# A change to a kernel

A Trainium2 kernel in raw Bass. Each change is traced through the code before it is run; then its result is given, and at the end why.

## The inputs

From the reference program:

~~~python
D_MODEL = 1024
BATCH = 1
SEQ = 512
DEPTH = 2
DEC_BATCH = 8
DEC_SEQ = 4
PAST_LEN = 2048
PAGE_SIZE = 128
N_EVEN = (DEPTH + 1) // 2
N_ODD = DEPTH // 2
HEAD_DIM = 64
A_HEADS = 8
A_KV_HEADS = 2
A_GROUP = A_HEADS // A_KV_HEADS
A_Q_W = A_HEADS * HEAD_DIM
A_KV_W = A_KV_HEADS * HEAD_DIM
WINDOW = 128
N_BUCKETS = 32
MAX_DISTANCE = 128
SG_GROUPS = 4
SG_GROUP_DIM = 128
SG_WIDTH = SG_GROUPS * SG_GROUP_DIM
CHUNK = 128
IN_EVEN = A_Q_W + 2 * A_KV_W + 2 * SG_WIDTH
MIX_EVEN = A_Q_W + SG_WIDTH
C_WIDTH = 512
CONV_WIDTH = 3
MLA_HEADS = 8
NOPE_DIM = 64
ROPE_DIM = 32
V_DIM = 64
Q_LORA = 768
KV_LORA = 256
ROPE_THETA = 10000.0
MLA_BLOCK = 128
IN_ODD = 3 * C_WIDTH + Q_LORA + KV_LORA + ROPE_DIM
MIX_ODD = C_WIDTH + MLA_HEADS * V_DIM
D_FF = 2816
EPS = 1e-6
NEG = -1e30
kernel_name = 'hybrid_swa_sgu_conv_mla_decoder_step'
~~~

The reference program's inputs, by name, type and shape:

~~~text
x_prompt: float32 [1, 512, 1024]
x_sample: float32 [8, 4, 1024]
cache_swa_k: float32 [1, 8, 128, 2, 64]
cache_swa_v: float32 [1, 8, 128, 2, 64]
state_conv: float32 [1, 8, 2, 512]
cache_mla_ckv: float32 [1, 160, 128, 256]
cache_mla_kpe: float32 [1, 160, 128, 32]
page_table: int32 [8, 16]
rel_bias: float32 [32, 8]
ffn1_norm: float32 [2, 1024]
ffn1_w_gate: float32 [2, 1024, 2816]
ffn1_w_up: float32 [2, 1024, 2816]
ffn1_w_down: float32 [2, 2816, 1024]
mix_norm: float32 [2, 1024]
ffn2_norm: float32 [2, 1024]
ffn2_w_gate: float32 [2, 1024, 2816]
ffn2_w_up: float32 [2, 1024, 2816]
ffn2_w_down: float32 [2, 2816, 1024]
even_w_in: float32 [1, 1024, 1792]
even_w_out: float32 [1, 1024, 1024]
attn_sinks: float32 [1, 8]
sgu_ln_g: float32 [1, 512]
sgu_ln_b: float32 [1, 512]
sgu_w: float32 [1, 4, 128, 128]
sgu_b: float32 [1, 4, 128]
odd_w_in: float32 [1, 1024, 2592]
odd_w_out: float32 [1, 1024, 1024]
conv_w: float32 [1, 3, 512]
mla_q_norm: float32 [1, 768]
mla_w_uq: float32 [1, 768, 768]
mla_kv_norm: float32 [1, 256]
mla_w_uk: float32 [1, 256, 8, 64]
mla_w_uv: float32 [1, 256, 8, 64]
final_norm: float32 [1024]
~~~

## The kernel

This version passes the check below. Parts that the changes do not touch are left out, as marked.

~~~python
from contextlib import ExitStack
import numpy as np
import concourse.bass as bass
from concourse import mybir
F32 = mybir.dt.float32
F32R = mybir.dt.float32r
I32 = mybir.dt.int32
ACT = mybir.ActivationFunctionType
ALU = mybir.AluOpType
AX = mybir.AxisListType.X
P = 128
D = 1024
SEQ = 512
DB, DS = 8, 4
NS = DB * DS
T = SEQ + NS
# ... lines 17 to 24 left out
HEADS = 8
# ... lines 26 to 28 left out
BLOCKS = SEQ // WIN
SGW = 512
SGT = SGW // P
CT = 4
Q_LORA = 768
QT = Q_LORA // P
KV_LORA = 256
KT = KV_LORA // P
NOPE, ROPE, VD = 64, 32, 64
QK = NOPE + ROPE
# ... lines 39 to 50 left out
ODD_IN = 3 * CT + QT + KT + 1
# ... lines 52 to 62 left out
def sumsq_steps(norm):
    return DT * (norm + 1) if norm < 5 else DT * (norm + 1) + QT + KT
def decoder_step(nc, d):
    ctx = ExitStack()
    with ctx:
# ... lines 68 to 99 left out
        ident = place("ident", [P, P])
# ... lines 101 to 158 left out
        w_uk_t = put("w_uk_t", [NOPE, HEADS, KV_LORA])
# ... lines 160 to 165 left out
        ckv = put("ckv", [P, KT, T])
        kpe = put("kpe", [P, T])
        conv_z = put("conv_z", [P, CT, SEQ + 2])
        conv_zs = put("conv_zs", [P, CT, DB, DS + 2])
        w_uk = put("w_uk", [P, KT, HEADS * NOPE])
        w_uv = put("w_uv", [P, KT, HEADS * VD])
# ... lines 172 to 174 left out
        kv_gain = put("kv_gain", [P, KT])
# ... lines 176 to 178 left out
        qa_new = put("qa_new", [P, KT, DB, NS])
        o_lat = put("o_lat", [P, KT, HEADS, NS])
# ... lines 181 to 187 left out
        qf = put("qf", [P, HEADS, T])
        kf = put("kf", [P, HEADS, SEQ])
        put = region(region_e, end_cq)
        v_mla = put("v_mla", [P, BLOCKS, HEADS * VD])
# ... lines 192 to 194 left out
        put = region(conv_z.manual_sbuf_range[0], conv_z.manual_sbuf_range[0] + size([P, CT, SEQ + 2]))
        pages += [put(f"page{s}", [P, KV_LORA + ROPE]) for s in range(6, 13)]
        put = region(gate.manual_sbuf_range[0], ident.manual_sbuf_range[0])
# ... lines 198 to 207 left out
        ckv_new = at("ckv_new", [DS, DB, KV_LORA], F32, w_uk_t.manual_sbuf_range[0])
        p_st = [at(f"p_st{s}", [P, PAGES, NS], F32, t.manual_sbuf_range[0]) for s, t in enumerate((cos, sin))]
        y = at("y", [P, DT, T], F32, region_e)
        ps = ctx.enter_context(nc.psum_tensor("ps", [P, 8, 512], F32))
        ps_flat = ps[:].rearrange("p b c -> p (b c)")
# ... lines 213 to 219 left out
        acc_read = sem("acc_read")
# ... lines 221 to 248 left out
        mix_done = sem("mix_done")
# ... lines 250 to 275 left out
        q_done = sem("q_done")
        kpe_done = sem("kpe_done")
        kf_ready = sem("kf_ready")
        kf_done = sem("kf_done")
        vm_ready = sem("vm_ready")
        vm_done = sem("vm_done")
        mla_scored = sem("mla_scored")
        mla_max = sem("mla_max")
        mla_exp = sem("mla_exp")
        mla_prob = sem("mla_prob")
        mla_turned = sem("mla_turned")
        mla_copied = sem("mla_copied")
        mla_out = sem("mla_out")
        qa_ready = sem("qa_ready")
        qa_done = sem("qa_done")
        new_turned = sem("new_turned")
        new_copied = sem("new_copied")
# ... lines 293 to 314 left out
        def swa_units(n):
            return sum(2 * len(swa_halves(b)) for b in range(n))
        FFNS = ((START["f0"], 0, 0), (START["f1"], 1, 2), (START["f2"], 2, 3), (START["f3"], 3, 5))
        S_EVEN, S_ODD = START["even"], START["odd"]
        EVEN_OUT, ODD_UQ = S_EVEN + EVEN_IN, S_ODD + ODD_IN
        ODD_OUT = ODD_UQ + HEADS
        LAST_G, LAST_U = S_EVEN + SGT, S_EVEN + 2 * SGT
        CQ0, CKV0, KPE = S_ODD + 3 * CT, S_ODD + 3 * CT + QT, S_ODD + 3 * CT + QT + KT
        EVEN_PIECES = BLOCKS + SGT + 1
        ODD_PIECES = CT + HEADS + 1
        SGU_PIECE, SWA_PIECE, SWA_S_PIECE = 0, SGT, SGT + BLOCKS
        CONV_PIECE, MLA_PIECE, MLA_S_PIECE = EVEN_PIECES, EVEN_PIECES + CT, EVEN_PIECES + CT + HEADS
        TURN_ORDER = [(j, i) for j in range(BLOCKS) for i in range(j, BLOCKS)]
        BY_LENGTH = list(reversed(range(BLOCKS)))
        EVEN_LOADS = 16 * (1 + 4 + 7 + 4)
        ODD_LOADS = 16 * (8 + CT)
        def panel_cols(n):
            return PANEL_K[n] * (QK if ODD_UQ <= n < ODD_OUT else P)
        def load_pages(eng, u):
            if u == 0 or u == 2:
                eng.wait_ge(table_landed, 16)
# ... lines 336 to 342 stand in the diff
            for g in range(UNIT * u, UNIT * (u + 1)):
                page = eng.value_load(table[0:1, g:g + 1], min_val=0, max_val=N_POOL - 1)
                eng.dma_start(pages[g % len(pages)][:], d["page_pool"][bass.ds(page, 1)].rearrange("a p c -> (a p) c"))\
                   .then_inc(pages_landed[u % UNIT_SLOTS], 16)
        block = ctx.enter_context(nc.Block())
        @block.sync
        def _(sp):
            def load_panel(n, slot, cols, src, first=False):
                if not first:
                    sp.wait_ge(w_lo_done, n - 1)
                sp.dma_start(raw[slot][:, 0:cols], src).then_inc(raw_landed[slot], 16)
            def load_ffn(start, gu, down, layer, first=False):
                for c in range(CHUNKS):
                    n0 = start + c * (2 * FT + DT)
                    i0 = 0
                    if first and c == 0:
                        for s in range(2):
                            load_panel(n0 + s, s, DT * P, gu[layer, 0, s], first=True)
                        i0 = 1
                    with sp.Fori(i0, FT) as i:
                        for s in range(2):
# ... lines 364 to 380 left out
            load_matrix(ODD_OUT, d["odd_out"], 0, 2)
# ... lines 382 to 384 left out
            load_matrix(ODD_OUT, d["odd_out"], 2)
# ... lines 386 to 395 left out
        def _(pe):
            def panel(n, slot, rhs_hi, rhs_lo, k, wait_input=None, m=P):
                pe.wait_ge(w_lo_done, n + 1)
                if not (isinstance(n, int) and n < 2):
                    pe.wait_ge(acc_read, n - 1)
# ... lines 401 to 437 left out
            def mixer_out(start, pieces):
                pe.wait_ge(mix_done, pieces)
# ... lines 440 to 444 left out
            def turn_g(tt):
# ... lines 446 to 451 left out
                for g in range(SGT):
                    last = pe.transpose(ps[0:rows, 4 + tt % 4, g * P:(g + 1) * P], pre[:, g, tt * P:tt * P + rows], ident[:])
# ... lines 454 to 469 left out
            def turn_v():
                pe.wait_ge(acc_read, EVEN_OUT)
                pe.wait_ge(mix_ready, SGU_PIECE + SGT)
                for n in range(BLOCKS):
                    pe.transpose(ps[:, 4, n * P:(n + 1) * P], pre[:, 13, n * P:(n + 1) * P], ident[:])
                for b in range(DB):
                    last = pe.transpose(ps[0:DS, 5 + b // 4, (b % 4) * P:(b % 4 + 1) * P],
                                        pre[:, 13, SEQ + b * DS:SEQ + (b + 1) * DS], ident[:])
                last.then_inc(v_turned, 1)
            def swa_score(n):
                if n == 0:
                    pe.wait_ge(acc_read, EVEN_OUT)
                k0 = swa_halves(n)[0]
                for h in range(HEADS):
# ... lines 484 to 486 left out
                    last = pe.matmul(ps_flat[:, h * 2 * WIN + k0 * WIN:(h + 1) * 2 * WIN],
# ... lines 488 to 491 left out
            def swa_values(n):
# ... lines 493 to 495 left out
                for kv in range(2):
                    pe.wait_ge(swa_prob, 2 * n + kv + 1)
                    for j in swa_halves(n):
                        if u >= 3:
                            pe.wait_ge(swa_copied, u - 2)
                        for hh in range(GROUP):
                            last = pe.transpose(ps[:, 4 + u % 3, hh * WIN:(hh + 1) * WIN],
                                                prob[n % 2][:, kv * GROUP + hh, j * WIN:(j + 1) * WIN], ident[:])
                        last.then_inc(swa_turned, 1)
                        u += 1
                if n:
                    pe.wait_ge(mix_done, SWA_PIECE + n)
# ... lines 508 to 515 left out
            def swa_sample_score():
# ... lines 517 to 519 left out
                for b in range(DB):
                    r = NS * (b % 4)
                    pe.matmul(ps[r:r + NS, b // 4, 0:WIN], q_bd[:, b, :], k_cache[:, b, :], start=True, stop=True)
                    last = pe.matmul(ps[r:r + NS, b // 4, WIN:WIN + DS], q_bd[:, b, :],
                                     pre[:, 12, SEQ + b * DS:SEQ + (b + 1) * DS], start=True, stop=True)
                last.then_inc(swa_scored, 1)
            def swa_sample_values():
                pe.wait_ge(swa_prob, 2 * BLOCKS + 1)
                pe.wait_ge(swa_copied, swa_units(BLOCKS))
                for g in range(2):
                    pe.transpose(ps[:, 4, g * P:(g + 1) * P], prob_s[:, g, 0:WIN], ident[:])
                    last = pe.transpose(ps[0:DS, 5, g * P:(g + 1) * P], prob_s[:, g, WIN:WIN + DS], ident[:])
                last.then_inc(swa_turned, 1)
                pe.wait_ge(swa_copied, swa_units(BLOCKS) + 2)
                pe.wait_ge(mix_done, SWA_PIECE + BLOCKS)
# ... lines 535 to 545 left out
                    n = S_EVEN + t
                    panel(n, n % 2, hx_hi, hx_lo, DT, split_input if t == 0 else None)
                    if t == 0:
                        stats(sumsq_steps(1))
                        pe.wait_ge(even_landed, EVEN_LOADS)
                    if SGT + 1 <= t <= SGT + 5:
                        turn_g(t - SGT - 1)
                swa_score(0)
                for g in range(SGT):
                    gate_matmul(g)
                turn_v()
                for n in range(BLOCKS):
                    if n + 1 < BLOCKS:
                        swa_score(n + 1)
                    else:
                        swa_sample_score()
                    swa_values(n)
                swa_sample_values()
                mixer_out(EVEN_OUT, EVEN_PIECES)
            def rotate(src, h):
                for a in range(2):
# ... lines 567 to 586 stand in the diff
                if h == 0:
                    pe.wait_ge(kf_done, HEADS + 1)
                    pe.wait_ge(q_done, HEADS)
                for k, i in enumerate(BY_LENGTH):
                    if h:
                        pe.wait_ge(mla_exp, BLOCKS * (h - 1) + k + 1)
                    pe.matmul(ps[:, i, 0:(i + 1) * P], qf[0:QK, h, i * P:(i + 1) * P], kf[0:QK, h, 0:(i + 1) * P],
                              start=True, stop=True).then_inc(mla_scored, 1)
            def mla_turn(h):
                if h:
                    pe.wait_ge(mla_copied, 3 * h)
                else:
                    pe.wait_ge(vm_done, BLOCKS)
                for k, i in enumerate(BY_LENGTH):
                    pe.wait_ge(mla_prob, BLOCKS * h + k + 1)
                    for j in range(i + 1):
                        s = TURN_ORDER.index((j, i))
                        last = pe.transpose(ps[:, 4 + s // 4, (s % 4) * P:(s % 4 + 1) * P], p_mla[:, i * (i + 1) // 2 + j, :], ident[:])
                last.then_inc(mla_turned, 1)
            def mla_values(h):
                if h >= 2:
                    pe.wait_ge(mix_done, MLA_PIECE + h - 1)
                r = VD * (h % 2)
                for j in range(BLOCKS):
                    s = TURN_ORDER.index((j, j))
                    pe.wait_ge(mla_copied, 3 * h + (s + BLOCKS - j - 1) // 4 + 1)
                    last = pe.matmul(ps[r:r + VD, 7, j * P:SEQ], v_mla[:, j, h * VD:(h + 1) * VD], p_mla_t[:, s:s + BLOCKS - j, :],
# ... lines 614 to 620 stand in the diff
                        pe.matmul(ps[0:QK, 4, (j * HEADS + h) * NS:(j * HEADS + h + 1) * NS], w_uk_t[:, h, j * QK:(j + 1) * QK], q_h,
                                  start=True, stop=True)
                    pe.matmul(ps[0:NOPE, 5, h * NS:(h + 1) * NS], w_uk_t[:, h, 2 * QK:KV_LORA], q_h, start=True, stop=True)
                    for c in range(KT):
# ... lines 625 to 645 stand in the diff
                    last = pe.transpose(ps[0:QK, 4 + g % 2, j * PAGE:(j + 1) * PAGE], pages[g % len(pages)][:, j * QK:(j + 1) * QK], ident[:])
                last.then_inc(page_turned, 1)
            def score_page(g):
                b, p = g // PAGES, g % PAGES
                r = NS * (b % 4)
                pe.wait_ge(keys_copied[g % 2], g // 2 + 1)
                if g == 0:
                    pe.wait_ge(mla_exp, BLOCKS * HEADS)
                if p == 0 and b >= 4:
                    pe.wait_ge(s_exp, b - 3)
                for j in range(3):
                    last = pe.matmul(ps_flat[r:r + NS, p * PAGE:(p + 1) * PAGE], qa[0:QK, j, b, :], keys_t[g % KT_SLOTS][:, j, :],
                                     start=(j == 0), stop=(j == 2))
# ... lines 659 to 664 stand in the diff
                for c in range(KT):
                    pe.matmul(new, qa_new[:, c, b, :], ckv[:, c, SEQ + b * DS:SEQ + (b + 1) * DS], start=(c == 0), stop=False)
                pe.matmul(new, qa[NOPE:QK, 2, b, :], kpe[NOPE:QK, SEQ + b * DS:SEQ + (b + 1) * DS], start=False, stop=True)\
                  .then_inc(s_new_ready, 1)
            def turn_probs(b):
                r = NS * (b % 4)
                pe.wait_ge(s_exp, b + 1)
                if b:
                    pe.wait_ge(s_copied, b)
                    pe.wait_ge(o_tok_done, b)
                if b == 5:
                    pe.wait_ge(o_lat_done, 1)
                one = ident[r:r + NS, r:r + NS]
                for p in range(PAGES):
                    pe.transpose(ps[:, 6, p * NS:(p + 1) * NS], p_s[r:r + NS, p * PAGE:(p + 1) * PAGE], one)
                pe.transpose(ps[0:DS, 7, KV_LORA + NS:KV_LORA + 2 * NS], p_s[r:r + NS, PAGES * PAGE:PAGES * PAGE + DS], one)\
                  .then_inc(s_turned, 1)
            def page_values(b):
                r = NS * (b % 4)
                pe.wait_ge(s_copied, b + 1)
                out = ps[r:r + NS, 7, 0:KV_LORA]
                for p in range(PAGES):
                    pe.matmul(out, p_st[b % 2][:, p, :], pages[(b * PAGES + p) % len(pages)][:, 0:KV_LORA], start=(p == 0), stop=False)
                pe.matmul(out, p_st2[:, b % 2, :], ckv_new[:, b, :], start=False, stop=True).then_inc(values_done, 1)
            def turn_latents(g):
                pe.wait_ge(o_tok_done, 4 * g + 4)
                for c in range(KT):
                    last = pe.transpose(ps[:, 6, c * P:(c + 1) * P], o_tok[:, c * P:(c + 1) * P], ident[:])
                last.then_inc(o_turned, 1)
            def sample():
                for b in range(DB + 1):
                    for p in range(PAGES):
                        g = b * PAGES + p
                        if b < DB:
# ... lines 699 to 704 stand in the diff
                            turn_probs(b - 1)
                        if b and p == AT_VALUES:
                            page_values(b - 1)
                        if b == 5 and p == 0:
                            turn_latents(0)
                turn_latents(1)
            def sample_out():
                pe.wait_ge(o_lat_done, 2)
                for h in range(HEADS):
                    r = VD * (h % 2)
                    for c in range(KT):
                        last = pe.matmul(ps[r:r + VD, 4, (h // 2) * NS:(h // 2 + 1) * NS], w_uv[:, c, h * VD:(h + 1) * VD], o_lat[:, c, h, :],
                                         start=(c == 0), stop=(c == KT - 1))
                last.then_inc(s_out, 1)
            def odd():
                def split_input(t):
                    pe.wait_ge(hx_done, 4 * DT + t + 1)
                for t in range(ODD_IN):
                    n = S_ODD + t
                    panel(n, n % 2, hx_hi, hx_lo, DT, split_input if t == 0 else None)
                    if t == 0:
                        stats(sumsq_steps(4))
                    if n == CKV0 + 1:
                        pe.wait_ge(rms_done, stat(4))
                        stats(DT * 5 + QT)
                for h in range(HEADS):
                    n = ODD_UQ + h
                    def split_cq(t):
                        pe.wait_ge(cq_done, t + 1)
                    panel(n, n % 2, cq_hi, cq_lo, QT, split_cq if h == 0 else None, m=QK)
                    if h == 0:
                        pe.wait_ge(rms_done, stat(4) + 1)
                        stats(DT * 5 + QT + KT)
                        pe.wait_ge(spare_landed, 48)
                        pe.wait_ge(acc_read, KPE + 1)
                        rotate(kpe, 0)
                    else:
                        pe.wait_ge(acc_read, n)
                        if h == 1:
                            pe.wait_ge(kpe_done, 1)
                        else:
# ... lines 746 to 758 stand in the diff
                    mla_turn(h)
# ... lines 760 to 767 stand in the diff
            by_distance()
            pe.wait_ge(consts_landed, CONSTS)
            ffn(*FFNS[0])
            even()
            ffn(*FFNS[1])
            ffn(*FFNS[2])
            odd()
            ffn(*FFNS[3])
            stats(sumsq_steps(6))
        @block.scalar
        def _(act):
            def split_hi(n, slot, cols):
                act.wait_ge(raw_landed[slot], 8 * (n - slot) + 16)
                if not (isinstance(n, int) and n < 2):
                    act.wait_ge(panel_done, n - 1)
                act.activation(w_hi[slot][:, 0:cols], raw[slot][:, 0:cols], ACT.Copy).then_inc(w_hi_done, 1)
            def split_next(n):
                if n + 2 < N_PANELS:
                    split_hi(n + 2, n % 2, panel_cols(n + 2))
            def root(k, terms):
# ... lines 788 to 792 left out
            def input_hi(norm, m):
                act.activation(tile_of(hx_hi, m), tile_of(x, m), ACT.Copy, scale=gains[:, norm, bass.ds(m, 1)])\
                   .then_inc(hx_hi_done, 1)
            def ffn(start, f, norm):
                for c in range(CHUNKS):
                    n0 = start + c * (2 * FT + DT)
                    h0 = (f * CHUNKS + c) * FT
                    def tile(i, cols):
                        split_hi(n0 + 2 * i + 2, n0 % 2, cols)
                        act.wait_ge(acc_read, n0 + 2 * i + 1)
# ... lines 803 to 805 left out
                        act.activation(tile_of(hid_hi, i), prod[:], ACT.Copy).then_inc(hid_hi_done, 1)
# ... lines 807 to 812 left out
                    def final_input(m):
                        if c == CHUNKS - 1 and norm + 1 < N_NORMS - 1:
                            act.wait_ge(acc_read, n1 + m + 1)
# ... lines 816 to 823 left out
            def mixer_out(start, norm):
                for m in range(DT):
                    split_next(start + m)
                    act.wait_ge(acc_read, start + m + 1)
                    input_hi(norm + 1, m)
            def mix_upper(out, src, ready, count):
                act.wait_ge(ready, count)
                act.activation(out, src, ACT.Copy).then_inc(mix_hi_done, 1)
# ... lines 832 to 840 left out
            def swa_copies(n):
# ... lines 842 to 844 left out
                for kv in range(2):
                    for j in swa_halves(n):
                        act.wait_ge(swa_turned, u + 1)
                        act.activation(prob_t[:, j, kv * GROUP:(kv + 1) * GROUP, :].rearrange("p h q -> p (h q)"), ps[:, 4 + u % 3, :], ACT.Copy)\
# ... lines 849 to 853 left out
            def even():
                for t in range(EVEN_IN):
# ... lines 856 to 859 left out
                    if t < 2 * SGT:
                        act.wait_ge(acc_read, n + 1)
# ... lines 862 to 870 left out
                act.activation(v_tok[:].rearrange("p n c -> p (n c)"), ps[:, 4, :], ACT.Copy).then_inc(v_tok_done, 1)
                act.activation(v_new[:].rearrange("p (a b) c -> p a (b c)", a=2), ps[0:DS, 5:7, :], ACT.Copy).then_inc(v_tok_done, 1)
# ... lines 873 to 883 left out
                act.activation(prob_st[:].rearrange("p g r -> p (g r)"), ps[:, 4, 0:2 * P], ACT.Copy).then_inc(swa_copied, 1)
                act.activation(prob_st2[:].rearrange("p g r -> p (g r)"), ps[0:DS, 5, 0:2 * P], ACT.Copy).then_inc(swa_copied, 1)
                act.wait_ge(swa_out, BLOCKS + 1)
                for kv in range(2):
                    r = kv * HD
                    last = act.activation(mix_hi[r:r + HD, 0:GROUP, SEQ:T].rearrange("p h (b t) -> p b h t", b=DB),
                                          ps[r:r + HD, 7, 0:DB * NS].rearrange("p (b g h t) -> p b g h t", b=DB, g=2, h=GROUP)[:, :, kv],
                                          ACT.Copy)
                last.then_inc(mix_hi_done, 1)
                mixer_out(EVEN_OUT, 1)
            def odd():
                for t in range(ODD_IN):
                    n = S_ODD + t
                    if t == 0:
                        root(stat(4), D)
                    split_next(n)
                    if t < 3 * CT and t % 3 == 2:
                        mix_upper(mix_hi[:, t // 3, :], prod[:], mix_ready, SGT + t // 3 + 1)
                    if CQ0 <= n < CKV0:
                        c = n - CQ0
                        act.wait_ge(acc_read, n + 1)
                        act.activation(cq_hi[:, c, :], (prod if c % 2 else silu)[:], ACT.Copy, scale=q_gain[:, c:c + 1]).then_inc(cq_hi_done, 1)
                    if n == KPE:
                        root(stat(4) + 1, Q_LORA)
                for h in range(HEADS):
                    split_next(ODD_UQ + h)
                    if h == 0:
                        root(stat(4) + 2, KV_LORA)
                    if h == 1:
                        act.wait_ge(kpe_done, 1)
                        for hh in range(HEADS):
# ... lines 915 to 925 stand in the diff
                        s = i * (i + 1) // 2
                        act.activation(p_mla[:, s:s + i + 1, :].rearrange("p j k -> p (j k)"), ps[:, i, 0:(i + 1) * P], ACT.Exp,
                                       bias=nmx[:, i:i + 1], scale=MLA_SCALE, accum_out=sm[:, i:i + 1]).then_inc(mla_exp, 1)
                values_of(0)
                values_of(1)
                exps(0)
                values_of(2)
                values_of(3)
                for h in range(HEADS):
                    act.wait_ge(mla_turned, h + 1)
                    if h:
                        act.wait_ge(mla_out, h)
                    for c in range(3):
                        n = min(4, len(TURN_ORDER) - 4 * c)
                        act.activation(p_mla_t[:, 4 * c:4 * c + n, :].rearrange("p s q -> p (s q)"), ps[:, 4 + c, 0:n * P], ACT.Copy)\
                           .then_inc(mla_copied, 1)
                    if h + 1 < HEADS:
# ... lines 943 to 950 stand in the diff
                        g = b * PAGES + p
                        if b < DB and p % 2:
                            act.wait_ge(page_turned, g + 1)
                            if g >= KT_SLOTS:
# ... lines 955 to 960 stand in the diff
                            q = (p - AT_EXP) // 2
                            act.activation(p_s[r:r + NS, q * 4 * PAGE:(q + 1) * 4 * PAGE], ps[r:r + NS, q, :], ACT.Exp,
                                           bias=nmx[r:r + NS, 3:4], scale=MLA_SCALE, accum_out=sm[r:r + NS, q:q + 1])
                        if b and p == AT_EXP + 6:
                            act.activation(p_s[r:r + NS, PAGES * PAGE:PAGES * PAGE + DS], s_new[r:r + NS, :], ACT.Exp,
                                           bias=nmx[r:r + NS, 3:4], scale=MLA_SCALE, accum_out=sm[r:r + NS, 4:5]).then_inc(s_exp, 1)
                        if b and p == AT_TURNED:
                            act.wait_ge(s_turned, b)
                            if b >= 3:
                                act.wait_ge(values_done, b - 2)
                            act.activation(p_st2[:, (b - 1) % 2, :], ps[0:DS, 7, KV_LORA + NS:KV_LORA + 2 * NS], ACT.Copy)
                            act.activation(p_st[(b - 1) % 2][:].rearrange("p j r -> p (j r)"), ps[:, 6, :], ACT.Copy).then_inc(s_copied, 1)
                mix_upper(mix_hi[:, CT:2 * CT, SEQ:T], ps[:, 4, 0:CT * NS].rearrange("p (h t) -> p h t", h=CT), s_out, 1)
                mixer_out(ODD_OUT, 4)
            act.wait_ge(consts_landed, CONSTS)
            act.wait_ge(x_landed, 16)
            for t in range(DT):
                input_hi(0, t)
            split_hi(0, 0, DT * P)
            split_hi(1, 1, DT * P)
            ffn(*FFNS[0])
# ... lines 982 to 988 left out
        def _(dve):
# ... lines 990 to 1005 left out
            def scaled(n, out, by, rows=P):
                dve.wait_ge(panel_done, n + 1)
                dve.tensor_tensor(halves(out), acc_of(n % 2, rows), halves(by), ALU.mult).then_inc(acc_read, 1)
# ... lines 1009 to 1012 left out
            def add_to_x(n, slot, m, factor):
                dve.wait_ge(panel_done, n + 1)
                xm = halves(tile_of(x, m))
                dve.scalar_tensor_tensor(out=xm, in0=acc_of(slot), scalar=factor, in1=xm, op0=ALU.mult, op1=ALU.add)\
                   .then_inc(acc_read, 1)
            def mix_lower(piece, out, src, hi):
                dve.wait_ge(mix_hi_done, piece + 1)
                dve.tensor_tensor(out, src, hi.bitcast(F32), ALU.subtract).then_inc(mix_done, 1)
            def ffn(start, f, norm):
                for c in range(CHUNKS):
                    n0 = start + c * (2 * FT + DT)
                    h0 = (f * CHUNKS + c) * FT
                    def tile(i, cols):
                        dve.wait_ge(panel_done, n0 + 2 * i + 1)
                        dve.tensor_tensor(halves(gate[:]), acc_of(n0 % 2), halves(rinv[:]), ALU.mult).then_inc(acc_read, 1)
                        split_lo(n0 + 2 * i + 2, n0 % 2, cols)
                        dve.wait_ge(panel_done, n0 + 2 * i + 2)
                        dve.tensor_tensor(halves(up[:]), acc_of((n0 + 1) % 2), halves(rinv[:]), ALU.mult).then_inc(acc_read, 1)
                        dve.wait_ge(silu_done, h0 + i + 1)
                        dve.wait_ge(acc_read, n0 + 2 * i + 2)
# ... lines 1033 to 1076 left out
            def gated(g):
                out = (up if g % 2 else prod)
                dve.wait_ge(gate_sum, g + 1)
                if g >= 2:
                    dve.wait_ge(mix_done, SGU_PIECE + g - 1)
                b0 = 4 + 2 * (g % 2)
                dve.tensor_tensor(out[:, 0:SEQ], ps[:, b0, :], pre[:, SGT + g, 0:SEQ], ALU.mult)
                dve.tensor_tensor(out[:, SEQ:T], ps[:, b0 + 1, 0:NS], pre[:, SGT + g, SEQ:T], ALU.mult).then_inc(mix_ready, 1)
            def gated_lower(g):
                mix_lower(SGU_PIECE + g, mix_lo[:, GROUP + g, :], (up if g % 2 else prod)[:], mix_hi[:, GROUP + g, :])
            def swa_softmax_in(n):
# ... lines 1088 to 1090 left out
                for kv in range(2):
                    four = slice(kv * GROUP, (kv + 1) * GROUP)
                    dve.wait_ge(swa_scored, 2 * n + kv + 1)
                    scores = ps_flat[:, 0:HEADS * 2 * WIN].rearrange("p (h k) -> p h k", h=HEADS)
# ... lines 1095 to 1134 left out
            def even():
                for t in range(EVEN_IN):
# ... lines 1137 to 1152 left out
                    if t == SGT + 8:
                        dve.wait_ge(acc_read, n + 1)
                        for kv in range(2):
                            r = kv * HD
                            last = dve.tensor_copy(
                                q_bd[r:r + HD, :, kv * GROUP * DS:(kv + 1) * GROUP * DS].rearrange("p b (h t) -> p b h t", h=GROUP),
                                pre[r:r + HD, 8:12, SEQ:T].rearrange("p h (b t) -> p b h t", b=DB))
# ... lines 1160 to 1179 left out
                for kv in range(2):
# ... lines 1181 to 1183 left out
                    last = dve.tensor_tensor(mix_lo[r:r + HD, 0:GROUP, SEQ:T].rearrange("p h (b t) -> p b h t", b=DB),
                                             ps[r:r + HD, 7, 0:DB * NS].rearrange("p (b g h t) -> p b g h t", b=DB, g=2, h=GROUP)[:, :, kv],
                                             mix_hi[r:r + HD, 0:GROUP, SEQ:T].bitcast(F32).rearrange("p h (b t) -> p b h t", b=DB), ALU.subtract)
                last.then_inc(mix_done, 1)
                mixer_out(EVEN_OUT, 1)
            def convolve(t):
                zs = conv_zs[:, t]
                out = prod[:, 0:SEQ]
                out_s = prod[:, SEQ:T].rearrange("p (b s) -> p b s", b=DB)
                link(dve.tensor_scalar(out, conv_z[:, t, 0:SEQ], conv_w[:, 0, t:t + 1], None, ALU.mult))
                link(dve.tensor_scalar(out_s, zs[:, :, 0:DS], conv_w[:, 0, t:t + 1], None, ALU.mult))
                for j in range(1, 3):
                    link(dve.scalar_tensor_tensor(out=out, in0=conv_z[:, t, j:j + SEQ], scalar=conv_w[:, j, t:t + 1], in1=out,
# ... lines 1197 to 1200 left out
            def rope(t2d, count):
                r = slice(NOPE, QK)
# ... lines 1203 to 1210 left out
            def mla_maxima(h):
                masked, found = {}, {}
                for k in range(BLOCKS + 2):
                    if k < BLOCKS:
                        i = BY_LENGTH[k]
                        diag = ps[:, i, i * P:(i + 1) * P]
                        dve.wait_ge(mla_scored, BLOCKS * h + k + 1)
                        masked[k] = mark(dve.tensor_tensor(diag, diag, causal[:], ALU.add))
                    if 1 <= k <= BLOCKS:
                        i = BY_LENGTH[k - 1]
                        dve.wait_ge(step, masked[k - 1])
                        found[k - 1] = mark(dve.tensor_reduce(mx[:, i:i + 1], ps[:, i, 0:(i + 1) * P], AX, ALU.max))
                    if k >= 2:
                        i = BY_LENGTH[k - 2]
                        dve.wait_ge(step, found[k - 2])
                        dve.tensor_scalar(nmx[:, i:i + 1], mx[:, i:i + 1], -MLA_SCALE, None, ALU.mult).then_inc(mla_max, 1)
            def mla_normalise(h):
                inverse = {}
                for k in range(BLOCKS + 1):
                    if k < BLOCKS:
                        i = BY_LENGTH[k]
                        dve.wait_ge(mla_exp, BLOCKS * h + k + 1)
                        inverse[k] = mark(dve.reciprocal(rs[:, i:i + 1], sm[:, i:i + 1]))
                    if k:
                        i = BY_LENGTH[k - 1]
                        p = p_mla[:, i * (i + 1) // 2:(i + 1) * (i + 2) // 2, :].rearrange("p j k -> p (j k)")
                        dve.wait_ge(step, inverse[k - 1])
                        dve.tensor_scalar(p, p, rs[:, i:i + 1], None, ALU.mult).then_inc(mla_prob, 1)
            def mla_lower(h):
                r = VD * (h % 2)
                mix_lower(MLA_PIECE + h, mix_lo[r:r + VD, CT + h // 2, 0:SEQ], ps[r:r + VD, 7, :], mix_hi[r:r + VD, CT + h // 2, 0:SEQ])
# ... lines 1242 to 1259 left out
            def sample_latents(g):
                dve.wait_ge(o_turned, g + 1)
                for c in range(KT):
# ... lines 1263 to 1284 left out
            def odd():
                for t in range(ODD_IN):
# ... lines 1287 to 1291 left out
                    if t < 3 * CT:
                        scaled(n, (gate, up, silu)[t % 3][:], rinv[:])
                        split_next(n)
                        dve.wait_ge(acc_read, n + 1)
                        if t % 3 == 1:
                            link(dve.tensor_tensor(conv_z[:, t // 3, 2:SEQ + 2], gate[:, 0:SEQ], up[:, 0:SEQ], ALU.mult))
                            link(dve.tensor_tensor(conv_zs[:, t // 3, :, 2:DS + 2], gate[:, SEQ:T].rearrange("p (b s) -> p b s", b=DB),
                                                   up[:, SEQ:T].rearrange("p (b s) -> p b s", b=DB), ALU.mult))
# ... lines 1300 to 1302 left out
                    elif n < CKV0:
# ... lines 1304 to 1310 left out
                        dve.wait_ge(acc_read, n + 1)
                        dve.scalar_tensor_tensor(out=cq_lo[:, c, :], in0=buf[:], scalar=q_gain[:, c:c + 1], in1=cq_hi[:, c, :].bitcast(F32),
                                                 op0=ALU.mult, op1=ALU.subtract).then_inc(cq_done, 1)
                    else:
                        scaled(n, kpe[:] if n == KPE else ckv[:, n - CKV0, :], rinv[:])
                        split_next(n)
                invert(stat(4) + 1, gate)
                for h in range(HEADS):
                    n = ODD_UQ + h
                    dve.wait_ge(panel_done, n + 1)
                    dve.tensor_tensor(halves(qf[0:QK, h, :]), acc_of(n % 2, QK), halves(gate[0:QK, :]), ALU.mult).then_inc(acc_read, 1)
                    split_next(n)
                    if h == 0:
                        invert(stat(4) + 2, up)
                        for c in range(KT):
                            dve.wait_ge(square_done, 5 * DT + QT + KT)
                            dve.scalar_tensor_tensor(out=ckv[:, c, :], in0=ckv[:, c, :], scalar=kv_gain[:, c:c + 1], in1=up[:],
                                                     op0=ALU.mult, op1=ALU.mult).then_inc(ckv_done, 1)
                        dve.wait_ge(spare_landed, 48)
                        rope(kpe[NOPE:QK, :], 1).then_inc(kpe_done, 1)
                    else:
# ... lines 1332 to 1343 stand in the diff
                    src = ps[0:rows, 4, j * HEADS * NS:(j + 1) * HEADS * NS] if j < 2 else ps[0:rows, 5, 0:HEADS * NS]
                    dve.tensor_copy(qa[0:rows, j].rearrange("p b (h t) -> p b h t", h=HEADS), src.rearrange("p (h b t) -> p b h t", h=HEADS, b=DB))
                for c in range(KT):
                    dve.tensor_copy(qa_new[:, c].rearrange("p b (h t) -> p b h t", h=HEADS),
# ... lines 1348 to 1353 stand in the diff
            dve.wait_ge(dist_ready, 1)
            dve.tensor_copy(by_dist[:], ps[0:HEADS, 7, 0:3 * WIN]).then_inc(dist_copied, 1)
            dve.wait_ge(consts_landed, CONSTS)
            for t in range(DT):
                input_lo(0, t)
            split_lo(0, 0, DT * P)
            split_lo(1, 1, DT * P)
            ffn(*FFNS[0])
            even()
            ffn(*FFNS[1])
            ffn(*FFNS[2])
            odd()
            ffn(*FFNS[3])
            invert(stat(6))
            for t in range(DT):
                dve.scalar_tensor_tensor(out=y[:, t, :], in0=x[:, t, :], scalar=gains[:, N_NORMS - 1, t:t + 1], in1=rinv[:],
                                         op0=ALU.mult, op1=ALU.mult).then_inc(y_done, 1)
        @block.gpsimd
        def _(pool):
            def add_square(k, src, first):
                pool.tensor_tensor(sumsq[:] if first else square[:], src, src, ALU.mult).then_inc(square_done, 1)
# ... lines 1375 to 1379 left out
            def x_squares(k0, n1):
                pool.wait_ge(acc_read, n1 + 1)
                add_square(k0, x[:, 0, :], True)
                with pool.Fori(1, DT) as m:
                    pool.wait_ge(acc_read, n1 + m + 1)
# ... lines 1385 to 1390 left out
            for t, name in ((ident, "ident"), (ones, "ones"), (gains, "gains"), (eps, "eps")):
# ... lines 1392 to 1421 left out
            pool.wait_ge(acc_read, EVEN_OUT)
            for name, t, c0, c1 in (("o_kp", 12, SEQ - WIN, SEQ), ("o_vp", 13, SEQ - WIN, SEQ), ("o_ks", 12, SEQ, T), ("o_vs", 13, SEQ, T)):
# ... lines 1424 to 1427 left out
            pool.wait_ge(mix_done, EVEN_PIECES)
            pool.wait_ge(stored_even, 16 * 5)
            for t, name in ((w_uk, "w_uk"), (w_uv, "w_uv"), (perm, "perm"), (conv_w, "conv_w"), (q_gain, "q_gain"), (kv_gain, "kv_gain"),
# ... lines 1431 to 1440 left out
            for c in range(QT):
                k = 5 * DT + c
                pool.wait_ge(acc_read, CQ0 + c + 1)
# ... lines 1444 to 1446 left out
            for c in range(KT):
                k = 5 * DT + QT + c
                pool.wait_ge(acc_read, CKV0 + c + 1)
# ... lines 1450 to 1453 left out
                add_square(k, ckv[:, c, :], c == 0)
            pool.dma_start(d["o_convp"], conv_z[:, :, SEQ:SEQ + 2]).then_inc(stored_conv, 16)
            pool.dma_start(d["o_convs"], conv_zs[:, :, :, DS:DS + 2]).then_inc(stored_conv, 16)
            pool.wait_ge(ckv_done, KT)
            pool.dma_start(d["o_ckv"], ckv[:]).then_inc(stored_odd, 16)
            pool.wait_ge(kpe_done, 1)
            pool.dma_start(d["o_kpe"], kpe[NOPE:QK, :]).then_inc(stored_odd, 16)
# ... lines 1461 to 1463 left out
            x_squares(6 * DT, ODD_OUT)
            x_squares(7 * DT, ffn_end(START["f3"]))
def rope_tables():
    half = ROPE // 2
    pos = np.concatenate([np.arange(SEQ), np.tile(PAGES * PAGE + np.arange(DS), DB)]).astype(np.float32)
    inv = np.exp(np.float32(-np.log(10000.0)) * np.arange(half, dtype=np.float32) / np.float32(half)).astype(np.float32)
# ... lines 1470 to 1472 left out
    for i in range(half):
        swap[half + i, i] = -1.0
        swap[i, half + i] = 1.0
    return cos, sin, swap
def constants():
    c = {"ident": np.eye(P, dtype=np.float32), "ones": np.ones((P, P), np.float32), "eps": np.full((P, 1), EPS, np.float32)}
# ... lines 1479 to 1486 left out
    pad = lambda a: np.concatenate([np.zeros((NOPE, a.shape[1]), np.float32), a, np.zeros((P - QK, a.shape[1]), np.float32)])
# ... lines 1488 to 1501 left out
def layout(i):
    a = constants()
    tok = np.concatenate([i["x_prompt"].reshape(SEQ, D), i["x_sample"].reshape(NS, D)], 0)
# ... lines 1505 to 1544 left out
    a["w_uk"] = uk.reshape(KT, P, HEADS * NOPE).transpose(1, 0, 2)
    a["w_uv"] = uv.reshape(KT, P, HEADS * VD).transpose(1, 0, 2)
# ... lines 1547 to 1552 left out
OUTPUTS = {"o_y": (P, DT, T), "o_kp": (P, WIN), "o_vp": (P, WIN), "o_ks": (P, NS), "o_vs": (P, NS), "o_kc": (DB, WIN - DS, P),
           "o_vc": (DB, WIN - DS, P), "o_sgu": (NS, SGW), "o_convp": (P, CT, 2), "o_convs": (P, CT, DB, 2), "o_ckv": (P, KT, T),
           "o_kpe": (ROPE, T)}
def results(o):
# ... lines 1557 to 1561 left out
    ckv = o["o_ckv"].transpose(2, 1, 0).reshape(T, KV_LORA)
    kpe = o["o_kpe"].T
    return (y[:SEQ].reshape(1, SEQ, D), y[SEQ:].reshape(DB, DS, D),
# ... lines 1565 to 1569 left out
            ckv[:SEQ].reshape(1, 1, SEQ, KV_LORA), kpe[:SEQ].reshape(1, 1, SEQ, ROPE),
            ckv[SEQ:].reshape(1, DB, DS, KV_LORA), kpe[SEQ:].reshape(1, DB, DS, ROPE))
# ... lines 1572 to 1582 left out
~~~

## The check

Each version is built for the chip and then run in the instruction-level simulator with its race detector on. The run must end, and the outputs must be finite and agree with the reference within bounds. A version can fail by a data race, a semaphore race, a deadlock, NaN or inf, wrong values, a read of memory that it has not written, or a refusal by the build. The simulator fills memory that was never written with NaN and refuses most reads of bytes that still belong to an earlier tile.

## Change 1, to the kernel above

~~~diff
--- before.py
+++ after.py
@@ -336,7 +336,7 @@
                 eng.wait_ge(q_done, HEADS)
                 eng.wait_ge(stored_conv, 32)
             if u in (EARLY_UNITS, EARLY_UNITS + 1):
-                eng.wait_ge(qa_ready, 1)
+                eng.wait_ge(mla_scored, BLOCKS * HEADS)
                 eng.wait_ge(qa_done, 1)
             if u >= UNIT_SLOTS:
                 eng.wait_ge(values_done, (u - UNIT_SLOTS) * UNIT // PAGES + 1)
@@ -567,20 +567,20 @@
                     last = pe.matmul(ps[NOPE:QK, 6 + a, 0:TH], perm[NOPE:QK, :], src[NOPE:QK, a * TH:(a + 1) * TH],
                                      start=True, stop=True)
                 last.then_inc(rotated, 1)
-            def nope_keys(h):
-                if h >= 2:
-                    pe.wait_ge(kf_done, h)
+            def nope_keys(p):
+                if p >= 2:
+                    pe.wait_ge(kf_done, 2 * p - 1)
                 for c in range(KT):
-                    last = pe.matmul(ps[0:NOPE, 4 + h % 2, :], w_uk[:, c, h * NOPE:(h + 1) * NOPE], ckv[:, c, 0:SEQ],
+                    last = pe.matmul(ps[:, 4 + p % 2, :], w_uk[:, c, p * P:(p + 1) * P], ckv[:, c, 0:SEQ],
                                      start=(c == 0), stop=(c == KT - 1))
                 last.then_inc(kf_ready, 1)
             def mla_values_of(j):
-                if j == 0:
-                    pe.wait_ge(q_done, HEADS)
+                if j == 1:
+                    pe.wait_ge(qa_done, 1)
                 if j >= 2:
                     pe.wait_ge(vm_done, j - 1)
                 for c in range(KT):
-                    last = pe.matmul(ps[:, 6 + j % 2, :], ckv[:, c, j * P:(j + 1) * P], w_uv[:, c, :],
+                    last = pe.matmul(ps[:, 7 - j % 2, :], ckv[:, c, j * P:(j + 1) * P], w_uv[:, c, :],
                                      start=(c == 0), stop=(c == KT - 1))
                 last.then_inc(vm_ready, 1)
             def mla_score(h):
@@ -614,7 +614,8 @@
                                      start=(j == 0), stop=(j == BLOCKS - 1))
                 last.then_inc(mla_out, 1)
             def absorb():
-                pe.wait_ge(mla_copied, 3 * HEADS)
+                pe.wait_ge(kf_done, HEADS + 1)
+                pe.wait_ge(q_done, HEADS)
                 for h in range(HEADS):
                     q_h = qf[0:NOPE, h, SEQ:T]
                     for j in range(2):
@@ -625,21 +626,23 @@
                         last = pe.matmul(ps[:, 6, (c * HEADS + h) * NS:(c * HEADS + h + 1) * NS], w_uk_t[:, h, c * P:(c + 1) * P], q_h,
                                          start=True, stop=True)
                 last.then_inc(qa_ready, 1)
-            def turn_new():
-                pe.wait_ge(qa_done, 1)
-                pe.wait_ge(mix_done, MLA_PIECE + HEADS)
-                for b in range(DB):
-                    for c in range(KT):
-                        s = b * KT + c
-                        last = pe.transpose(ps[0:DS, 4 + s // 4, (s % 4) * P:(s % 4 + 1) * P],
-                                            ckv[:, c, SEQ + b * DS:SEQ + (b + 1) * DS], ident[:])
+            def turn_new(half):
+                if half == 0:
+                    pe.wait_ge(mla_copied, 3 * HEADS)
+                    pe.wait_ge(mix_done, MLA_PIECE + HEADS)
+                else:
+                    pe.wait_ge(new_copied, 1)
+                for s in range(4 * KT):
+                    b, c = 4 * half + s // KT, s % KT
+                    last = pe.transpose(ps[0:DS, 6 + s // 4, (s % 4) * P:(s % 4 + 1) * P],
+                                        ckv[:, c, SEQ + b * DS:SEQ + (b + 1) * DS], ident[:])
                 last.then_inc(new_turned, 1)
             def turn_page(g):
                 u = g // UNIT
                 if g % UNIT == 0:
                     pe.wait_ge(pages_landed[u % UNIT_SLOTS], 16 * UNIT * (u // UNIT_SLOTS + 1))
                 if g < 2:
-                    pe.wait_ge(new_copied, 1)
+                    pe.wait_ge(mla_copied, 3 * HEADS)
                 else:
                     pe.wait_ge(keys_copied[g % 2], g // 2)
                 for j in range(3):
@@ -659,6 +662,8 @@
                 last.then_inc(page_scored, 1)
             def score_new(b):
                 r = NS * (b % 4)
+                if b == 0:
+                    pe.wait_ge(new_copied, 2)
                 if b >= 4:
                     pe.wait_ge(o_tok_done, b - 3)
                 new = ps[r:r + NS, 7, KV_LORA:KV_LORA + DS]
@@ -699,6 +704,8 @@
                             turn_page(g)
                         if 2 <= g < DB * PAGES + 2:
                             score_page(g - 2)
+                        if b == 0 and p == 6:
+                            turn_new(1)
                         if b and p == 1:
                             score_new(b - 1)
                         if b and p == AT_TURN:
@@ -746,13 +753,15 @@
                             pe.wait_ge(q_done, h - 1)
                         rotate(qf[:, h - 1, :], h)
                 pe.wait_ge(ckv_done, KT)
-                for h in range(HEADS):
-                    nope_keys(h)
-                    if h == 3:
-                        pe.wait_ge(acc_read, ODD_OUT)
-                        pe.wait_ge(q_done, HEADS - 1)
-                        rotate(qf[:, HEADS - 1, :], HEADS)
+                nope_keys(0)
+                nope_keys(1)
+                pe.wait_ge(acc_read, ODD_OUT)
+                pe.wait_ge(q_done, HEADS - 1)
+                rotate(qf[:, HEADS - 1, :], HEADS)
+                nope_keys(2)
+                nope_keys(3)
                 mla_score(0)
+                absorb()
                 for j in range(BLOCKS):
                     mla_values_of(j)
                 for h in range(HEADS):
@@ -760,8 +769,7 @@
                     if h + 1 < HEADS:
                         mla_score(h + 1)
                     mla_values(h)
-                absorb()
-                turn_new()
+                turn_new(0)
                 sample()
                 sample_out()
                 mixer_out(ODD_OUT, EVEN_PIECES + ODD_PIECES)
@@ -915,11 +923,12 @@
                             last = act.activation(kf[NOPE:QK, hh, :], kpe[NOPE:QK, 0:SEQ], ACT.Copy)
                         last.then_inc(kf_done, 1)
                 for h in range(HEADS):
-                    act.wait_ge(kf_ready, h + 1)
-                    act.activation(kf[0:NOPE, h, :], ps[0:NOPE, 4 + h % 2, :], ACT.Copy).then_inc(kf_done, 1)
+                    act.wait_ge(kf_ready, h // 2 + 1)
+                    r = NOPE * (h % 2)
+                    act.activation(kf[0:NOPE, h, :], ps[r:r + NOPE, 4 + h // 2 % 2, :], ACT.Copy).then_inc(kf_done, 1)
                 def values_of(j):
                     act.wait_ge(vm_ready, j + 1)
-                    act.activation(v_mla[:, j, :], ps[:, 6 + j % 2, :], ACT.Copy).then_inc(vm_done, 1)
+                    act.activation(v_mla[:, j, :], ps[:, 7 - j % 2, :], ACT.Copy).then_inc(vm_done, 1)
                 def exps(h):
                     for k, i in enumerate(BY_LENGTH):
                         act.wait_ge(mla_max, BLOCKS * h + k + 1)
@@ -943,8 +952,11 @@
                         exps(h + 1)
                     r = VD * (h % 2)
                     mix_upper(mix_hi[r:r + VD, CT + h // 2, 0:SEQ], ps[r:r + VD, 7, :], mla_out, h + 1)
-                act.wait_ge(new_turned, 1)
-                act.activation(ckv_new[:].rearrange("p b c -> p (b c)"), ps_flat[0:DS, 4 * 512:8 * 512], ACT.Copy).then_inc(new_copied, 1)
+                def copy_new(half):
+                    act.wait_ge(new_turned, half + 1)
+                    act.activation(ckv_new[:, 4 * half:4 * half + 4, :].rearrange("p b c -> p (b c)"), ps_flat[0:DS, 6 * 512:8 * 512], ACT.Copy)\
+                       .then_inc(new_copied, 1)
+                copy_new(0)
                 for b in range(DB + 1):
                     r = NS * ((b - 1) % 4)
                     for p in range(PAGES):
@@ -955,6 +967,8 @@
                                 act.wait_ge(page_scored, g - KT_SLOTS + 1)
                             act.activation(keys_t[g % KT_SLOTS][:].rearrange("p j k -> p (j k)"), ps[0:QK, 5, 0:3 * PAGE], ACT.Copy)\
                                .then_inc(keys_copied[1], 1)
+                        if b == 0 and p == 7:
+                            copy_new(1)
                         if b and p == AT_EXP:
                             act.wait_ge(s_max, b)
                         if b and AT_EXP <= p < AT_EXP + 8 and p % 2 == 0:
@@ -1332,12 +1346,6 @@
                         rope(qf[NOPE:QK, h - 1, :], h + 1).then_inc(q_done, 1)
                 rope(qf[NOPE:QK, HEADS - 1, :], HEADS + 1).then_inc(q_done, 1)
                 mla_maxima(0)
-                mla_normalise(0)
-                for h in range(HEADS):
-                    if h + 1 < HEADS:
-                        mla_maxima(h + 1)
-                        mla_normalise(h + 1)
-                    mla_lower(h)
                 dve.wait_ge(qa_ready, 1)
                 for j in range(3):
                     rows = QK if j < 2 else NOPE
@@ -1348,6 +1356,12 @@
                                     ps[:, 6, c * HEADS * NS:(c + 1) * HEADS * NS].rearrange("p (h b t) -> p b h t", h=HEADS, b=DB))
                 dve.tensor_copy(qa[NOPE:QK, 2].rearrange("p b (h t) -> p b h t", h=HEADS),
                                 qf[NOPE:QK, :, SEQ:T].rearrange("p h (b t) -> p b h t", b=DB)).then_inc(qa_done, 1)
+                mla_normalise(0)
+                for h in range(HEADS):
+                    if h + 1 < HEADS:
+                        mla_maxima(h + 1)
+                        mla_normalise(h + 1)
+                    mla_lower(h)
                 sample()
                 mix_lower(MLA_S_PIECE, mix_lo[:, CT:2 * CT, SEQ:T], ps[:, 4, 0:CT * NS].rearrange("p (h t) -> p h t", h=CT), mix_hi[:, CT:2 * CT, SEQ:T])
                 mixer_out(ODD_OUT, 4)
~~~

### Trace

1. The diff, in order.
 - `load_pages`: units `EARLY_UNITS` and `EARLY_UNITS + 1` wait for `mla_scored` 32 instead of `qa_ready` 1; `qa_done` 1 stays.
 - `nope_keys(p)`: two heads per matmul, 128 output partitions, bank 4 + p%2, `kf_done` wait 2p-1.
 - `mla_values_of(j)`: bank 7 - j%2, `qa_done` wait at j=1, `q_done` wait gone.
 - `absorb`: waits `kf_done` 9 and `q_done` 8, and moves ahead of the values.
 - `turn_new(half)`: banks 6 and 7, twice; `turn_page` for g<2 waits `mla_copied` 24.
 - `score_new(0)`: waits `new_copied` 2. `turn_new(1)` sits at b=0, p=6.
 - PE order: keys 0, 1, rotation 8, keys 2, 3, score 0, absorb.
 - ACT: `kf` copies from partition 0 or 64, values banks, `copy_new(half)`, second call at p=7.
 - DVE: the `qa` copies move between `mla_maxima(0)` and `mla_normalise(0)`.

2. Key pairs. `w_uk[:, c, p * P:(p + 1) * P]` holds heads 2p and 2p+1, 64 columns each. The output is `ps[:, 4 + p % 2, :]`, 512 columns, one bank. ACT waits `kf_ready, h // 2 + 1`: h=0 and 1 wait 1, h=4 waits 3, h=7 waits 4; PE gives 4 increments. Bank `4 + h // 2 % 2`: h=0,1 bank 4; h=2,3 bank 5; h=4,5 bank 4; h=7 bank 5, partitions 64-127. The heads match.

3. Is a bank overwritten too soon? `kf_done` gets 1 from the rope copy, then 1 per head. p=2 waits 3, so heads 0 and 1 are copied out of bank 4. p=3 waits 5, so heads 2 and 3 are out of bank 5. p=0 and 1 use the banks that heads 0 and 1 used before, after `ckv_done` KT. Nothing new is touched except partitions 64-127 of the same banks, which the bank-level guards already cover.

4. Is the new ACT operand legal? It reads fp32 PSUM at partition 64 for 64 rows and writes SBUF from partition 0. The Trainium skill's PSUM page lets ScalarE read PSUM; it takes an operand's partitions from dim 0 of that operand's own pattern. Both starts are quadrant starts and both counts are 64. The skill states no requirement that input and output start alike for ScalarE.

5. Rotation 8 in its new place. It waits `acc_read` ODD_OUT and `q_done` 7, then writes banks 6 and 7. Keys use 4 and 5. DVE's seventh rope (head 6) needs rotation 7, already issued in the head loop. DVE then gives `q_done` 8. ACT is copying keys and needs only `kf_ready`. No cycle.

6. `absorb` early. It writes banks 4, 5, 6. Banks 4 and 5 were last read by the `kf` copies: `kf_done` 9 = 1 + 8. Bank 6 was last read by rope: `q_done` 8. Its inputs: `qf[0:NOPE, h, SEQ:T]` is written before rotation 8, since PE waited `acc_read` ODD_OUT. `w_uk_t` has no wait inside the old or new function; PE takes `spare_landed` 48 at h=0 of the query panels. Which three loads that counts is in left-out lines, so the printed text neither confirms nor contradicts it.

7. Values after absorb. j=0 goes to bank 7, whose last reader was rope, covered by `q_done` 8. j=1 goes to bank 6, which DVE reads for `qa_new`; `qa_done` 1 covers it. j=2 goes to 7 after `vm_done` 1, j=3 to 6 after `vm_done` 2. ACT reads `7 - j % 2`: 7, 6, 7, 6. `mla_turn(0)` writes banks 4-6 after `vm_done` 4, and PE has already passed `qa_done`, so banks 4 and 5 are free of DVE reads.

8. Could the order lock? DVE: `mla_maxima(0)` needs `mla_scored` 1..4, issued before absorb; then `qa_ready` 1, which needs only earlier ropes and key copies; then `qa_done`. PE at j=1 waits for that. ACT's `values_of(0)` needs `vm_ready` 1, before the PE wait; `values_of(1)` follows `qa_done`; `exps(0)` needs `mla_max`, already given. PE j=2 and j=3 need `vm_done` 1 and 2, both ahead of `exps(0)`. `mla_normalise(0)` then waits `mla_exp`, supplied by ACT. Every chain ends.

9. DVE reading what it wrote: the last `qa` copy reads `qf[NOPE:QK, :, SEQ:T]` from rope. `absorb` waited `q_done` 8 and `qa_ready` came after it, so that read is ordered by semaphore. The moved copies use no `mark`, so the `step` numbers are unaffected.

10. `turn_new(0)`: s=0..3 bank 6, s=4..7 bank 7, b=0..3. Bank 6 is free by `mla_copied` 24, bank 7 by `mix_done` MLA_PIECE+8. `copy_new(0)` reads 1024 columns into `ckv_new[:, 0:4, :]`, 4 x 256 = 1024. `ckv_new` lies over `w_uk_t`; the readers in `absorb` finished long before `new_turned`.

11. `turn_page(0)` and (1) write banks 4 and 5; `mla_copied` 24 closes those reads. The old wait also kept `ckv_new` ready, so who guards that now? `turn_new(1)` at p=6 waits `new_copied` 1, writes banks 6 and 7, with b=4..7. During b=0 scoring uses columns 0..2047, banks 0-3, and pages use 4 and 5. ACT at p=7 first copies page 7, then waits `new_turned` 2. PE issues `turn_new(1)` before `turn_page(7)`, so ACT is fed. `score_new(0)` waits `new_copied` 2 before writing bank 7; `turn_probs(0)` writes bank 6 afterwards, and `page_values` reads `ckv_new` after that same observed count.

12. Early page loads. Old `qa_ready` came after the last `mla_values`; `mla_scored` 32 comes before `mla_values(6)` and (7). Do those pages lie over `v_mla` or `p_mla_t`? The EARLY_UNITS pages' addresses are left out. If they lie over `qf` and `kf`, `mla_scored` 32 closes the score reads and `qa_done` closes absorb's and DVE's. The paired `qa_done` wait fits `qf`, but the placement is not printed. No printed line shows an overlap with `v_mla`. Count 32 is reached exactly: 4 x 8.

13. `qa` and `qa_new` are now written while attention is running. `qa_new` is placed among `w_uv`, `kv_gain` and `o_lat`, of which `w_uv` lives through this phase; `qa` itself is in unseen lines. `keys_t` is still first written after `turn_new(0)`'s waits, so its write is no earlier relative to the attention reads.

14. No printed access is left unordered and no wait lacks its increments. The riskiest new access is the early page DMA beside `mla_values(6)`, closed for `qf`/`kf` by `eng.wait_ge(mla_scored, BLOCKS * HEADS)` with `qa_done`; the remaining risk is hidden placement, which would show as a data race. The forecast is a pass.

Verdict before the run: it passes the check (chance of passing: 82 in 100).

### Result

The version passed the check.

## Why change 1 passed

A near version failed with a data race:

~~~text
RaceCondition: Single-core race (core 0)
READ(kf_137) without proper synchronization with prior op WRITE(page44_193) that updates pages_landed11 to 16, but this READ only waited on pages_landed11 >= 0. The prior op is SDMA packets on SWDGE queue 0 (qPoolDynamic) engines 0,1,2,3,4,5,6,7,8,9,10,11,12,13,14,15 (#62 on engine 0).
[cut]
~~~

From that version to this one:

~~~diff
--- before.py
+++ after.py
@@ -337,5 +337,5 @@
                 eng.wait_ge(stored_conv, 32)
             if u in (EARLY_UNITS, EARLY_UNITS + 1):
-                eng.wait_ge(qa_ready, 1)
+                eng.wait_ge(mla_scored, BLOCKS * HEADS)
                 eng.wait_ge(qa_done, 1)
             if u >= UNIT_SLOTS:
~~~

The riskiest effect is on the early page loads. `absorb()` now runs before the head loop, so `qa_ready` and `qa_done` both rise before `mla_score(1)` to `mla_score(7)`, and those matmuls still read `kf`. In the old order `absorb()` came after all heads, so `qa_ready` 1 implied that every score matmul had finished.

The near version kept `eng.wait_ge(qa_ready, 1)`. Its message names a READ of `kf` unordered with a WRITE to `page44`, a page DMA on the Pool queue that updates `pages_landed11`. So `page44` overlies bytes of `kf`, and the load could start while scoring still needed them. The reader is likely a score matmul; the message does not name its instruction.

The passing version waits `eng.wait_ge(mla_scored, BLOCKS * HEADS)`. Each score matmul increments `mla_scored` once, 4 × 8 = 32, so the load starts only after all reads of `kf`. `eng.wait_ge(qa_done, 1)` stays; it covers the reads of `qf` by `absorb()` and by the last `qa` copy, should an early page lie over `qf`, which the printed lines do not show.

The rule, from the code and the message: a DMA that reuses a buffer other engines read must be ordered after the last of those reads, as by waits on counts that are reached only once those reads are done.

The trace in hindsight. The forecast was right. Step 12 decided it: it found `mla_scored` 32 and `qa_done` as the closing pair and recounted 4 x 8. Step 12 rested on left-out placement, offering `qf` and `kf` as the memory under the early pages; the message confirms `kf`, while `qf` stays unprinted. Its doubt about `v_mla` and `p_mla_t` is settled for the checker by the pass. Steps 6 and 13 also leaned on left-out lines, the `spare_landed` loads and the place of `qa`; the pass raises no fault there. Step 4's doubt over unequal start partitions is settled for the build and simulator only; a chip run is not run.

To carry over. When a producer is moved earlier, look for DMAs that used its semaphore as a sign that other, later readers were done, and check that their wait now counts the last reader of the reused buffer.
